# Reordering of the end of the first block (last two attention pairs, gates and y split) and of the rope angle computation across the Tensor, Scalar and Vector engines

A Trainium2 kernel in raw Bass, reviewed for correctness before it was run.

## The reference

~~~python
import math
import jax, jax.numpy as jnp
from jax import lax
import numpy as np
D_MODEL = 2048
BATCH = 1
SEQ = 512
DEPTH = 1
N_MIXERS = 3
HEAD_DIM = 64
N_HEADS = D_MODEL // HEAD_DIM
BRANCH = N_HEADS * HEAD_DIM
N_KV_A = N_HEADS // 8
KV_A = N_KV_A * HEAD_DIM
WINDOW = 128
BLOCK = 128
NORM_EPS = 1e-6
NEG = -1e30
A_COLS = BRANCH + 2 * KV_A + BRANCH
B_COLS = 4 * BRANCH
C_COLS = 4 * BRANCH + N_HEADS
def _n_layers_of(kind):
    return sum(1 for i in range(DEPTH) if i % N_MIXERS == kind)
def _alibi_slopes(n):
    return jnp.asarray(2.0 ** (-8.0 * np.arange(1, n + 1, dtype=np.float32) / n), dtype=jnp.float32)
def rmsnorm(x, g):
    xf = x.astype(jnp.float32)
    r = lax.rsqrt(jnp.mean(xf * xf, axis=-1, keepdims=True) + NORM_EPS)
    return (xf * r * g.astype(jnp.float32)).astype(x.dtype)
def swa_sink_mixer(h, w_in, sinks):
    B, S, _ = h.shape
    nb = S // BLOCK
    G = N_HEADS // N_KV_A
    q, k, v, z = jnp.split(h @ w_in, [BRANCH, BRANCH + KV_A, BRANCH + 2 * KV_A], axis=-1)
    q = q.reshape(B, nb, BLOCK, N_KV_A, G, HEAD_DIM).astype(jnp.float32)
    k = k.reshape(B, nb, BLOCK, N_KV_A, HEAD_DIM).astype(jnp.float32)
    v = v.reshape(B, nb, BLOCK, N_KV_A, HEAD_DIM).astype(jnp.float32)
    def band(a):
        prev = jnp.concatenate([jnp.zeros_like(a[:, :1]), a[:, :-1]], axis=1)
        return jnp.concatenate([prev, a], axis=2)
    kb, vb = band(k), band(v)
    scores = jnp.einsum('bnqhgd,bnkhd->bnhgqk', q, kb) * (HEAD_DIM ** -0.5)
    qi = jnp.arange(BLOCK)[:, None]
    kj = jnp.arange(2 * BLOCK)[None, :]
    dist = (qi + BLOCK - kj).astype(jnp.float32)
    s_pos = jnp.arange(nb)[:, None, None] * BLOCK - BLOCK + kj[None]
    valid = (dist >= 0) & (dist < WINDOW) & (s_pos >= 0)
    slopes = _alibi_slopes(N_HEADS).reshape(N_KV_A, G)
    scores = scores - slopes[:, :, None, None] * dist
    scores = jnp.where(valid[None, :, None, None], scores, NEG)
    sink = sinks.astype(jnp.float32).reshape(N_KV_A, G)
    sink_col = jnp.broadcast_to(sink[None, None, :, :, None, None], scores.shape[:-1] + (1,))
    p = jax.nn.softmax(jnp.concatenate([scores, sink_col], axis=-1), axis=-1)[..., :-1]
    o = jnp.einsum('bnhgqk,bnkhd->bnqhgd', p, vb).reshape(B, S, BRANCH)
    return o, z
def stick_breaking_mixer(h, w_in):
    B, S, _ = h.shape
    nb = S // BLOCK
    q, k, v, z = jnp.split(h @ w_in, 4, axis=-1)
    q = q.reshape(B, nb, BLOCK, N_HEADS, HEAD_DIM).transpose(1, 0, 3, 2, 4).astype(jnp.float32)
    k = k.reshape(B, S, N_HEADS, HEAD_DIM).astype(jnp.float32)
    v = v.reshape(B, S, N_HEADS, HEAD_DIM).astype(jnp.float32)
    s_pos = jnp.arange(S)
    scale = HEAD_DIM ** -0.5
    def block(args):
        qb, n = args
        t_pos = n * BLOCK + jnp.arange(BLOCK)
        logits = jnp.einsum('bhqd,bshd->bhqs', qb, k) * scale
        before = s_pos[None, :] < t_pos[:, None]
        log_fail = jnp.where(before, jax.nn.log_sigmoid(-logits), 0.0)
        incl = lax.cumsum(log_fail, axis=3, reverse=True)
        suffix = jnp.concatenate([incl[..., 1:], jnp.zeros_like(incl[..., :1])], axis=-1)
        a = jnp.where(before, jnp.exp(jax.nn.log_sigmoid(logits) + suffix), 0.0)
        return jnp.einsum('bhqs,bshd->bqhd', a, v)
    o = lax.map(block, (q, jnp.arange(nb)))
    o = o.transpose(1, 0, 2, 3, 4).reshape(B, S, BRANCH)
    return o, z
def forgetting_mixer(h, w_in, b_f):
    B, S, _ = h.shape
    nb = S // BLOCK
    q, k, v, z, f_logit = jnp.split(h @ w_in, [BRANCH, 2 * BRANCH, 3 * BRANCH, 4 * BRANCH], axis=-1)
    log_f = jax.nn.log_sigmoid(f_logit.astype(jnp.float32) + b_f.astype(jnp.float32))
    cum = lax.cumsum(log_f, axis=1).transpose(0, 2, 1)
    q = q.reshape(B, nb, BLOCK, N_HEADS, HEAD_DIM).transpose(1, 0, 3, 2, 4).astype(jnp.float32)
    cq = cum.reshape(B, N_HEADS, nb, BLOCK).transpose(2, 0, 1, 3)
    k = k.reshape(B, S, N_HEADS, HEAD_DIM).astype(jnp.float32)
    v = v.reshape(B, S, N_HEADS, HEAD_DIM).astype(jnp.float32)
    s_pos = jnp.arange(S)
    scale = HEAD_DIM ** -0.5
    def block(args):
        qb, cqb, n = args
        t_pos = n * BLOCK + jnp.arange(BLOCK)
        logits = jnp.einsum('bhqd,bshd->bhqs', qb, k) * scale + cqb[..., :, None] - cum[:, :, None, :]
        causal = s_pos[None, :] <= t_pos[:, None]
        p = jax.nn.softmax(jnp.where(causal, logits, NEG), axis=-1)
        return jnp.einsum('bhqs,bshd->bqhd', p, v)
    o = lax.map(block, (q, cq, jnp.arange(nb)))
    o = o.transpose(1, 0, 2, 3, 4).reshape(B, S, BRANCH)
    return o, z
def first_inputs(seed: int = 0) -> dict:
    key = jax.random.key(seed)
    ks = jax.random.split(key, 12)
    n_a, n_b, n_c = _n_layers_of(0), _n_layers_of(1), _n_layers_of(2)
    f32 = jnp.float32
    nrm = jax.random.normal
    return {
        "x": nrm(ks[0], (BATCH, SEQ, D_MODEL), f32),
        "g_pre": 1.0 + 0.02 * nrm(ks[1], (DEPTH, D_MODEL), f32),
        "g_post": 1.0 + 0.02 * nrm(ks[2], (DEPTH, D_MODEL), f32),
        "w_in_a": nrm(ks[3], (n_a, D_MODEL, A_COLS), f32) * D_MODEL ** -0.5,
        "w_out_a": nrm(ks[4], (n_a, BRANCH, D_MODEL), f32) * BRANCH ** -0.5,
        "sinks_a": 0.5 * nrm(ks[5], (n_a, N_HEADS), f32),
        "w_in_b": nrm(ks[6], (n_b, D_MODEL, B_COLS), f32) * D_MODEL ** -0.5,
        "w_out_b": nrm(ks[7], (n_b, BRANCH, D_MODEL), f32) * BRANCH ** -0.5,
        "w_in_c": nrm(ks[8], (n_c, D_MODEL, C_COLS), f32) * D_MODEL ** -0.5,
        "b_f_c": 1.0 + 5.0 * jax.random.uniform(ks[9], (n_c, N_HEADS), f32),
        "w_out_c": nrm(ks[10], (n_c, BRANCH, D_MODEL), f32) * BRANCH ** -0.5,
    }
def first_block(x, g_pre, g_post, w_in_a, w_out_a, sinks_a, w_in_b, w_out_b, w_in_c, b_f_c, w_out_c):
    for i in range(DEPTH):
        kind, j = i % N_MIXERS, i // N_MIXERS
        h = rmsnorm(x, g_pre[i])
        if kind == 0:
            o, z = swa_sink_mixer(h, w_in_a[j], sinks_a[j])
            w_out = w_out_a[j]
        elif kind == 1:
            o, z = stick_breaking_mixer(h, w_in_b[j])
            w_out = w_out_b[j]
        else:
            o, z = forgetting_mixer(h, w_in_c[j], b_f_c[j])
            w_out = w_out_c[j]
        y = (o.astype(z.dtype) * jax.nn.silu(z)) @ w_out
        x = x + rmsnorm(y, g_post[i])
    return x
DEPTH_2 = 2
MEM_TOKENS = 256
EPS = 1e-6
ROPE_THETA = 10000.0
Q_BLOCK = 128
MLA_HEADS = D_MODEL // 256
QK_NOPE_DIM = 128
QK_ROPE_DIM = 64
QK_HEAD_DIM = QK_NOPE_DIM + QK_ROPE_DIM
V_HEAD_DIM = 128
Q_LORA_RANK = D_MODEL // 4
KV_LORA_RANK = D_MODEL // 8
MLA_WIDTH = MLA_HEADS * V_HEAD_DIM
CONV_WIDTH = D_MODEL // 4
CONV_K = 3
MEM_HEADS = 4
MEM_HEAD_DIM = D_MODEL // 16
MEM_WIDTH = MEM_HEADS * MEM_HEAD_DIM
MIX_WIDTH = MLA_WIDTH + CONV_WIDTH + MEM_WIDTH
IN_SPLITS = (Q_LORA_RANK, KV_LORA_RANK, QK_ROPE_DIM, CONV_WIDTH, CONV_WIDTH, CONV_WIDTH, MEM_WIDTH, MIX_WIDTH)
IN_COLS = Q_LORA_RANK + KV_LORA_RANK + QK_ROPE_DIM + 3 * CONV_WIDTH + MEM_WIDTH + MIX_WIDTH
def rmsnorm_2(x, g):
    x32 = x.astype(jnp.float32)
    y = x32 * lax.rsqrt(jnp.mean(x32 * x32, axis=-1, keepdims=True) + EPS)
    return (y * g.astype(jnp.float32)).astype(x.dtype)
def rope_tables(positions):
    inv_freq = 1.0 / (ROPE_THETA ** (jnp.arange(0, QK_ROPE_DIM, 2, dtype=jnp.float32) / QK_ROPE_DIM))
    ang = positions.astype(jnp.float32)[..., None] * inv_freq
    return jnp.cos(ang), jnp.sin(ang)
def apply_rope(x, cos, sin):
    half = x.shape[-1] // 2
    x32 = x.astype(jnp.float32)
    x1, x2 = x32[..., :half], x32[..., half:]
    return jnp.concatenate([x1 * cos - x2 * sin, x2 * cos + x1 * sin], axis=-1).astype(x.dtype)
def split_cols(z):
    idx = list(np.cumsum(IN_SPLITS)[:-1])
    return jnp.split(z, idx, axis=-1)
def mla_attention(q, k, v):
    b, s, h, dq = q.shape
    nb = s // Q_BLOCK
    scale = QK_HEAD_DIM ** -0.5
    qb = q.reshape(b, nb, Q_BLOCK, h, dq).transpose(1, 0, 2, 3, 4)
    def block(qi):
        sc = jnp.einsum('bqhd,bkhd->bhqk', qi, k).astype(jnp.float32) * scale
        p = jax.nn.softmax(sc, axis=-1).astype(v.dtype)
        return jnp.einsum('bhqk,bkhd->bqhd', p, v)
    o = lax.map(block, qb)
    return o.transpose(1, 0, 2, 3, 4).reshape(b, s, h * V_HEAD_DIM)
def short_gated_conv(gb, gc, xin, w):
    u = gc * xin
    up = jnp.pad(u, ((0, 0), (1, 1), (0, 0)))
    conv = up[:, :-2] * w[0] + up[:, 1:-1] * w[1] + up[:, 2:] * w[2]
    return gb * conv
def memory_attention(q, mem_n, w_mk, w_mv):
    b, m, _ = mem_n.shape
    mk = (mem_n @ w_mk).reshape(b, m, MEM_HEADS, MEM_HEAD_DIM)
    mv = (mem_n @ w_mv).reshape(b, m, MEM_HEADS, MEM_HEAD_DIM)
    sc = jnp.einsum('bshd,bmhd->bhsm', q, mk).astype(jnp.float32) * (MEM_HEAD_DIM ** -0.5)
    p = jax.nn.softmax(sc, axis=-1).astype(mv.dtype)
    o = jnp.einsum('bhsm,bmhd->bshd', p, mv)
    return o.reshape(b, q.shape[1], MEM_WIDTH)
def second_inputs(seed: int = 0) -> dict:
    key = jax.random.key(seed)
    ks = jax.random.split(key, 16)
    f32 = jnp.float32
    def w(k, shape, fan_in):
        return jax.random.normal(k, shape, f32) * (fan_in ** -0.5)
    def gain(k, shape):
        return 1.0 + 0.02 * jax.random.normal(k, shape, f32)
    x = jax.random.normal(ks[0], (BATCH, SEQ, D_MODEL), f32)
    mem = jax.random.normal(ks[1], (BATCH, MEM_TOKENS, D_MODEL), f32)
    offset = jax.random.randint(ks[2], (BATCH, 1), 0, 4096, dtype=jnp.int32)
    positions = (offset + jnp.arange(SEQ, dtype=jnp.int32)[None, :]).astype(jnp.int32)
    return {
        "x": x,
        "mem": mem,
        "positions": positions,
        "pre_norm_g": gain(ks[3], (DEPTH_2, D_MODEL)),
        "w_in": w(ks[4], (DEPTH_2, D_MODEL, IN_COLS), D_MODEL),
        "q_norm_g": gain(ks[5], (DEPTH_2, Q_LORA_RANK)),
        "w_uq": w(ks[6], (DEPTH_2, Q_LORA_RANK, MLA_HEADS * QK_HEAD_DIM), Q_LORA_RANK),
        "kv_norm_g": gain(ks[7], (DEPTH_2, KV_LORA_RANK)),
        "w_ukv": w(ks[8], (DEPTH_2, KV_LORA_RANK, MLA_HEADS * (QK_NOPE_DIM + V_HEAD_DIM)), KV_LORA_RANK),
        "conv_w": w(ks[9], (DEPTH_2, CONV_K, CONV_WIDTH), CONV_K),
        "mem_norm_g": gain(ks[10], (DEPTH_2, D_MODEL)),
        "w_mk": w(ks[11], (DEPTH_2, D_MODEL, MEM_WIDTH), D_MODEL),
        "w_mv": w(ks[12], (DEPTH_2, D_MODEL, MEM_WIDTH), D_MODEL),
        "w_o": w(ks[13], (DEPTH_2, MIX_WIDTH, D_MODEL), MIX_WIDTH),
        "post_norm_g": gain(ks[14], (DEPTH_2, D_MODEL)),
    }
def second_block(x, mem, positions, pre_norm_g, w_in, q_norm_g, w_uq, kv_norm_g, w_ukv, conv_w,
              mem_norm_g, w_mk, w_mv, w_o, post_norm_g):
    b, s, _ = x.shape
    cos, sin = rope_tables(positions)
    for l in range(DEPTH_2):
        h = rmsnorm_2(x, pre_norm_g[l])
        z = h @ w_in[l]
        q_lat, kv_lat, k_pe, gb, gc, xin, q_mem, gate = split_cols(z)
        q = (rmsnorm_2(q_lat, q_norm_g[l]) @ w_uq[l]).reshape(b, s, MLA_HEADS, QK_HEAD_DIM)
        q = jnp.concatenate([q[..., :QK_NOPE_DIM],
                             apply_rope(q[..., QK_NOPE_DIM:], cos[:, :, None, :], sin[:, :, None, :])], axis=-1)
        kv = (rmsnorm_2(kv_lat, kv_norm_g[l]) @ w_ukv[l]).reshape(b, s, MLA_HEADS, QK_NOPE_DIM + V_HEAD_DIM)
        k_nope, v = kv[..., :QK_NOPE_DIM], kv[..., QK_NOPE_DIM:]
        k_pe = apply_rope(k_pe, cos, sin)
        k = jnp.concatenate([k_nope, jnp.broadcast_to(k_pe[:, :, None, :], (b, s, MLA_HEADS, QK_ROPE_DIM))], axis=-1)
        a_out = mla_attention(q, k, v)
        c_out = short_gated_conv(gb, gc, xin, conv_w[l])
        mem_n = rmsnorm_2(mem, mem_norm_g[l])
        m_out = memory_attention(q_mem.reshape(b, s, MEM_HEADS, MEM_HEAD_DIM), mem_n, w_mk[l], w_mv[l])
        y = jnp.concatenate([a_out, c_out, m_out], axis=-1) * jax.nn.silu(gate)
        o = y @ w_o[l]
        x = x + rmsnorm_2(o, post_norm_g[l])
    return x
def setup_inputs(seed=0):
    out = dict(first_inputs(seed))
    for name, value in second_inputs(seed + 1).items():
        if name != "x":
            out[name + "_2"] = value
    return out
def reference(
    x, g_pre, g_post, w_in_a, w_out_a, sinks_a, w_in_b, w_out_b, w_in_c, b_f_c, w_out_c, mem_2,
    positions_2, pre_norm_g_2, w_in_2, q_norm_g_2, w_uq_2, kv_norm_g_2, w_ukv_2, conv_w_2,
    mem_norm_g_2, w_mk_2, w_mv_2, w_o_2, post_norm_g_2,
):
    x = first_block(
        x, g_pre, g_post, w_in_a, w_out_a, sinks_a, w_in_b, w_out_b, w_in_c, b_f_c, w_out_c,
    )
    return second_block(
        x, mem_2, positions_2, pre_norm_g_2, w_in_2, q_norm_g_2, w_uq_2, kv_norm_g_2, w_ukv_2,
        conv_w_2, mem_norm_g_2, w_mk_2, w_mv_2, w_o_2, post_norm_g_2,
    )
_drawn_inputs = setup_inputs
def setup_inputs(seed=0):
    import zlib
    import numpy as np
    out = dict(_drawn_inputs(seed))
    spreads = {}
    factors = {'q_norm_g_2': 8.0, 'kv_norm_g_2': 8.0, 'mem_norm_g_2': 8.0, 'post_norm_g_2': 3.068}
    for name, (base, spread) in spreads.items():
        noise = np.random.default_rng([zlib.crc32(name.encode()), seed]).standard_normal(out[name].shape)
        drawn = base * np.exp(spread * noise) if base else spread * noise
        out[name] = __import__('jax').numpy.asarray(drawn.astype(out[name].dtype))
    for name, factor in factors.items():
        out[name] = (out[name] * factor).astype(out[name].dtype)
    return out
~~~

## The kernel before

This version passed the check below.

Parts that the change does not touch are left out, as marked.

~~~python
def build(nc, xT, memT, mem, pos, gains, gain_row, sinks, consts, window, w1, w2, out):
    from contextlib import ExitStack
    import numpy as np
    import concourse.bass as bass
    from concourse import mybir
    F32, F32R, I32 = mybir.dt.float32, mybir.dt.float32r, mybir.dt.int32
    ACT = mybir.ActivationFunctionType
    ALU = mybir.AluOpType
    AX = mybir.AxisListType
    P = 128
    D, S, MEM = 2048, 512, 256
    KT, TB, MB = D // P, S // P, MEM // P
    EPS = 1e-6
    CW = KT * P
    HD, PAIRS, KVH = 64, 16, 4
    HALVES = (slice(0, HD), slice(HD, 2 * HD))
    PAIR1 = 4
    N1 = PAIR1 + 2 * PAIRS
    LAYERS, MLA, MH, CT = 2, 8, 4, 4
    WO, MEMORY, QL, KVL, KPE, CONV, QM, HEAD = 0, 16, 25, 29, 31, 32, 44, 48
    N2 = HEAD + 3 * MLA
    KEYS, VALUES, MVT = (1, 3, 5, 7), (8, 0, 2, 4, 6), (4, 3, 3, 3, 3)
    MEMS = (5, 4)
    MW = [MVT[VALUES.index(n)] * 512 if n in VALUES else CW for n in range(len(KEYS + VALUES))]
    QRT, KVRT = 4, 2
    QW = (2 * P, P)
    UK = [QRT * w for w in QW]
    UV = UK[0] + KVRT * P
    HW = (UV + KVRT * 2 * P, UK[1] + KVRT * P)
    MLA_SCALE, MEM_SCALE = (128 + 64) ** -0.5, P ** -0.5
    PRE1, POST, MEMG, GL, GN = 0, 16, 64, 96, 34
    PRE, QG, KVG, TAP = 0, 16, 20, 22
    IDENT, ONES, SLOPE, FREQ, PHASE, SIGN, C_COLS = 0, 128, 256, 288, 289, 290, 291
    TWO_PI, PI = float(2 * np.pi), float(np.float32(np.pi))
    TURN_A = 6.28125
    TURN_B = float(np.round((TWO_PI - TURN_A) * 2 ** 20) / 2 ** 20)
    TURN_C = TWO_PI - TURN_A - TURN_B
# ... lines 38 to 50 left out
    A, B = PAIRS - 2, PAIRS - 1
    q_a, q_b, z_a, z_b = chunk1(PAIR1, A), chunk1(PAIR1 + 1, A), chunk1(PAIR1, B), chunk1(PAIR1 + 1, B)
    wo_first = chunk1(PAIR1 + 2, B)
    X_PARTS = (slice(0, 2), slice(2, 4), slice(4, 8), slice(8, 12), slice(12, 16))
    FIRST = (slice(0, 512), slice(512, 1024), slice(1024, 2048))
    POSTN, PREN, QN, KVN = 2, 3, 4, 5
    def norm_no(l, which):
        return l * 4 + which
    SQ_LAYER = KT + KT + QRT + KVRT
    QUADS, BLK = P // 32, 32
    SEEN = 2 * TB - 1
    T1 = QUADS * 2 * SEEN * BLK
    ODD = KT // 2
    HT = 2
    CG = D // 512
    XR = 3
    SQUARES = (10, 11, 12, 13, 8, 9, 14, 15, 0, 1, 2, 3, 4, 5, 6, 7)
    FIRST_SQUARES = SQUARES[:2]
    STORE_FIRST, STORE_LAST = (5, 6), (4, 7, 0, 1, 2, 3)
    EARLY = 5
    SPLIT_AT = (0, 1, 3, 4, 6, 7, 9, 10)
# ... lines 72 to 76 left out
    turned_dram = nc.dram_tensor("turned", (P, T1), F32, kind="Internal").ap()
    residual = nc.dram_tensor("residual", (LAYERS + 1, P, KT * S), F32, kind="Internal").ap()\
        .rearrange("l p c -> p l c")
    ctx = ExitStack()
    with ctx:
# ... lines 82 to 148 left out
        acc = [ctx.enter_context(nc.psum_tensor(f"acc{s}", [P, 512], F32)) for s in range(2)]
        ov = [ctx.enter_context(nc.psum_tensor(f"ov{s}", [P, 512], F32)) for s in range(2)]
        sc = ctx.enter_context(nc.psum_tensor("sc", [P, 2048], F32))
# ... lines 152 to 167 left out
        def sem(name):
            return ctx.enter_context(nc.semaphore(name))
# ... lines 170 to 292 left out
        def _(pool):
# ... lines 294 to 323 left out
            with pool.Fori(0, KVH // 2) as n:
                for j in range(2):
                    with pool.Fori(0, PAIRS // KVH) as m:
# ... lines 327 to 330 left out
                        for done, half_ in enumerate(HALVES):
                            pool.wait_ge(kcur_done, i * 3 + done + 1)
                            settle()
                            pool.tensor_copy(k_lo[half_, P:P + S], k_lo_all[HALVES[j], tile(n)]).then_inc(kcur_done, 1)
                        pool.wait_ge(kcur_done, i * 3 + 3)
                        settle()
                        pool.wait_ge(v_in, 1)
                        pool.wait_ge(values1, i + 1)
                        settle()
                        for half_ in HALVES:
# ... lines 341 to 369 left out
        def _(pe):
# ... lines 371 to 382 left out
            def features_low_last(c, x_hi, x_lo):
# ... lines 384 to 393 left out
                ins.then_inc(chunk_done, 1)
            def features(c, x_hi, x_lo, meanwhile=(), last_reader=False):
                begin(c)
                for k in range(KT):
# ... lines 398 to 423 left out
            def features_behind_x(c, d, before):
# ... lines 425 to 440 left out
                ins.then_inc(chunk_done, 1)
            def rows(c, at, tiles, to, x_hi, x_lo, n, meanwhile=()):
                pe.wait_ge(lo_done, c.n + 1)
                cols = CW // tiles
                for b in range(n // P):
                    for pause, other in meanwhile:
                        if b == pause:
                            other()
                    for j in range(tiles):
                        w, x = tile(j, cols), slice((at + j) * n + b * P, (at + j) * n + (b + 1) * P)
                        ins = passes(to(b), hi[c.slot][:, w], lo[c.slot][:, w], x_hi[:, x], x_lo[:, x],
                                     at + j == 0, at + j == KT - 1, True)
                ins.then_inc(chunk_done, 1)
            def rows_low_last(c, tiles, to, x_hi, x_lo, n, meanwhile):
                pe.wait_ge(hi_done, c.n + 1)
                cols = CW // tiles
                for low_ in range(2):
                    if low_:
                        pe.wait_ge(lo_done, c.n + 1)
                    for b in range(n // P):
                        for pause, other in meanwhile:
                            if (low_, b) == pause:
                                other()
                        for j in range(tiles):
                            w, x = tile(j, cols), slice(j * n + b * P, j * n + (b + 1) * P)
                            if low_:
                                ins = pe.matmul(to(b), x_hi[:, x], lo[c.slot][:, w], start=False, stop=False)
# ... lines 468 to 471 left out
            def sums(count_on, squares, of=sqacc):
                pe.wait_ge(count_on, squares)
                for b in range(TB):
                    ins = pe.matmul(ov[0][:, b:b + 1], of[:, tile(b, P)], ones[:, 0:1], start=True, stop=True)
                ins.then_inc(sums_done, 1)
            def spread(no, to, n=S, diag=dg):
# ... lines 478 to 484 left out
            features_first()
            rows_low_last(chunk1(2), KT // 2, lambda b: bank(b, 256), h_hi, h_lo, S,
                          (((1, 1), first_sums),))
            rows(chunk1(3), KT // 2, KT // 2, lambda b: bank(b, 256), h_hi, h_lo, S, ((1, lambda: spread(0, ov[0][:, :])),))
            def scores_first(i):
                pe.wait_ge(q_split, i + 1)
                pe.wait_ge(kcur_done, i * 3 + 3)
                for b in range(TB):
                    for par in range(2):
                        to = bank(2 * par + b // 2, 256, b % 2 * 256)
                        q, k = tile(par * TB + b, P), slice(b * P, b * P + 256)
                        pe.matmul(to, q1[:, q], k_hi[:, k], start=True, stop=False)
                        ins = pe.matmul(to, q1[:, q], k_lo[:, k], start=False, stop=True)
                ins.then_inc(scores1, 1)
            def values_first(i):
                pe.wait_ge(pt1_in, i * (QUADS * 16) + QUADS * 16)
                pe.wait_ge(vcur_done, i * 2 + 2)
                pe.wait_ge(y1, i + 1)
                for kb in range(TB):
                    at, n = 2 * kb * BLK, (2 if kb < TB - 1 else 1) * BLK
                    for par, rows_ in enumerate(HALVES):
                        to = ov[par][rows_, kb * P:kb * P + QUADS * n].rearrange("p (b a i) -> p a b i", a=QUADS, i=BLK)
                        src = pt1[:, 0:T1].rearrange("p (a n x) -> p a n x", a=QUADS, n=2)[:, :, par, at:at + n]
                        src = src.rearrange("p a (b i) -> p a b i", i=BLK)
                        ins = pe.matmul(to, vcur[:, kb * P + par * HD:kb * P + (par + 1) * HD], src,
                                        start=kb == 0, stop=kb == TB - 1, skip_group_check=True)
                ins.then_inc(values1, 1)
            def pair(i, first):
                features(chunk1(PAIR1, i), h_hi, h_lo,
                         meanwhile=[(9, lambda: spread(1, ov[1][:, 0:MEM], MEM, zt))] if first else [])
                features(chunk1(PAIR1 + 1, i), h_hi, h_lo,
                         meanwhile=[(6, lambda: scores_first(i))] if first else
                         [(6, lambda: scores_first(i)), (10, lambda: values_first(i - 1))])
            pair(0, True)
            with pe.Fori(1, A) as i:
                pair(i, False)
            features(q_a, h_hi, h_lo)
            features(q_b, h_hi, h_lo, meanwhile=[(6, lambda: scores_first(A)), (10, lambda: values_first(A - 1))])
            features(z_a, h_hi, h_lo, meanwhile=[(12, lambda: scores_first(B))])
            features(z_b, h_hi, h_lo, meanwhile=[(3, lambda: values_first(A))], last_reader=True)
            def high(c, k, first):
                pe.matmul(acc[c.slot][:, :], hi[c.slot][:, tile(k, P)], h_hi[:, tile(k)], start=first, stop=False)
                pe.matmul(acc[c.slot][:, :], hi[c.slot][:, tile(k, P)], h_lo[:, tile(k)], start=False, stop=False)
            def low(c, k, last):
                return pe.matmul(acc[c.slot][:, :], lo[c.slot][:, tile(k, P)], h_hi[:, tile(k)], start=False, stop=last)
            def features_behind_y(l, p, before, last_values, values_at):
                c, d, lag, more = chunk2(l, p), chunk2(l, p + 1), KT // 2, 3
                begin(c)
                for k in range(KT - 1):
                    if k == values_at:
                        last_values()
                    pe.wait_ge(y_done, before + (k + 1))
                    k_tile(c, k, h_hi, h_lo, k == 0, False)
                    if k == lag:
                        pe.wait_ge(hi_done, d.n + 1)
                        pe.wait_ge(evacuated[d.slot], d.accs)
                    if k >= lag:
                        high(d, k - lag, k == lag)
                for k in range(KT - 1 - lag, KT - 1 - lag + more):
                    high(d, k, False)
# ... lines 545 to 552 left out
            def out_product(l):
                with pe.Fori(1, KT // 2) as i:
                    for p in range(2):
                        features(chunk2(l, WO + p, i, 2), h_hi, h_lo)
            features_behind_y(0, WO, 0, lambda: values_first(B), 11)
            for l in range(LAYERS):
                out_product(l)
                def memory_keys(c, to, pause=0, meanwhile=None):
                    ch = chunk2(l, MEMORY + KEYS[c])
                    pe.wait_ge(lo_done, ch.n + 1)
                    for k in range(KT):
                        if k == pause and meanwhile is not None:
                            meanwhile()
                        w, x = tile(k, P), tile(k, MEM)
                        ins = passes(to, hi[ch.slot][:, w], lo[ch.slot][:, w], m_hi[:, x], m_lo[:, x], k == 0, k == KT - 1)
                    ins.then_inc(chunk_done, 1)
                def memory_values(c):
# ... lines 570 to 572 left out
                    for b in range(MB):
                        for j in range(MVT[c]):
                            k = sum(MVT[:c]) + j
                            w, x = tile(j), slice(k * MEM + b * P, k * MEM + (b + 1) * P)
                            ins = passes(bank(2 + b), hi[ch.slot][:, w], lo[ch.slot][:, w], m_hi[:, x], m_lo[:, x],
                                         first and j == 0, last and j == MVT[c] - 1, True)
                    ins.then_inc(chunk_done, 1)
                pe.wait_ge(m_done, l * ODD + ODD)
                memory_values(1)
                sums(added, sq_no(l, PREN) + 2)
                memory_keys(0, ov[1][:, 0:MEM], 12, lambda: spread(norm_no(l, POSTN), bank(0)))
                memory_values(2)
                memory_keys(1, ov[1][:, MEM:2 * MEM])
                memory_values(3)
                memory_keys(2, bank(1, MEM))
# ... lines 588 to 591 left out
                features_low_last(chunk2(l, QL + 2), h_hi, h_lo)
                features(chunk2(l, QL + 3), h_hi, h_lo, meanwhile=[(12, lambda: sums(added, sq_no(l, QN) + 2))])
                def spread_prenorm():
                    pe.wait_ge(mk_in, l * 2 + 2)
                    spread(norm_no(l, PREN), bank(1))
                features(chunk2(l, KVL), h_hi, h_lo, meanwhile=[(8, spread_prenorm)])
                sums(added, sq_no(l, KVN) + 2, qacc)
                features(chunk2(l, KVL + 1), h_hi, h_lo)
                spread(norm_no(l, QN), bank(0))
                features(chunk2(l, KPE), h_hi, h_lo)
                sums(added, sq_no(l, KVN) + (KVRT + 2), qacc)
                with pe.Fori(0, CT // 2) as i:
                    for j in range(6):
                        features(chunk2(l, CONV + j, i, 6), h_hi, h_lo)
                spread(norm_no(l, KVN), bank(1))
                def scores_mem(c):
# ... lines 608 to 620 left out
                def values_mem(c):
# ... lines 622 to 624 left out
                    for k in range(MB):
                        w = slice(k * 512 + c * P, k * 512 + (c + 1) * P)
                        ins = passes(ov[0][:, :], mv_hi[:, w], mv_lo[:, w], ptm_hi[:, tile(k)], ptm_lo[:, tile(k)],
                                     k == 0, k == MB - 1)
                    ins.then_inc(values_m, 1)
                features(chunk2(l, QM), h_hi, h_lo)
                for c in range(1, MH):
                    features(chunk2(l, QM + c), h_hi, h_lo,
# ... lines 633 to 755 left out
        def _(act):
            def split(c, width=CW):
                act.wait_ge(loaded[c.slot], (c.uses + 1) * 16)
                if c.back is not None:
                    act.wait_ge(chunk_done, c.n + (1 - c.back))
                act.activation(hi[c.slot][:, 0:width], raw[c.slot][:, 0:width], ACT.Copy).then_inc(hi_done, 1)
            def multiplied(c):
                act.wait_ge(chunk_done, c.n + 1)
            def square(src, no, slot):
                act.wait_ge(added, no + 1)
                act.activation(sq[:, tile(slot)], src, ACT.Square).then_inc(squared, 1)
            def y_hi_tile(t):
                act.activation(h_hi[:, tile(t)], g[:, tile(t)], ACT.Copy).then_inc(y_hi_done, 1)
            act.wait_ge(gains_in, 16)
# ... lines 770 to 798 left out
            act.wait_ge(memrows_in, 32)
            for b, rows_ in enumerate((memrow0, memrow1)):
                ins = act.activation(rows_[:, :], rows_[:, :], ACT.Square, accum_out=ss[:, b:b + 1])
            ins.then_inc(mem_ss, 1)
            act.wait_ge(mem_ss, 1)
            split(chunk1(PAIR1))
            for c in range(2):
                act.wait_ge(evacuated[chunk1(c).slot], 2)
                for j in range(2):
                    for half_ in range(2):
                        ins = act.activation(k_hi_all[HALVES[half_], tile(2 * c + j)], kt[HALVES[j], tile(c)], ACT.Copy)
                ins.then_inc(k_hi_in, 1)
            multiplied(chunk1(3))
            for b in range(TB):
                ins = act.activation(vall[:, tile(b, 256)], bank(b, 256), ACT.Copy, scale=r_rows[:, b:b + 1])
            ins.then_inc(v_in, 1)
            def q_hi(i, qc):
                act.wait_ge(evacuated[qc.slot], qc.accs + 1)
                act.wait_ge(scores1, i + 1)
                for par, half_ in enumerate(HALVES):
                    ins = act.activation(q1[half_, tile(par)], qt[half_, :], ACT.Copy)
                ins.then_inc(q_hi_done, 1)
            def exps_first(i):
                for par in range(2):
# ... lines 823 to 826 left out
                    act.activation(es[:, tile(par, TB)], es[:, tile(par, TB)], ACT.Exp).then_inc(exp1, 1)
            def tanh_first(i, zc, first=False):
                act.wait_ge(evacuated[zc.slot], zc.accs + 1)
                if not first:
                    act.wait_ge(sg_done, i)
                act.activation(tz, zt[:, :], ACT.Tanh, scale=0.5).then_inc(tanh1, 1)
            def pair(i, first):
                qc, zc = chunk1(PAIR1, i), chunk1(PAIR1 + 1, i)
                split(zc)
                q_hi(i, qc)
                split(chunk1(PAIR1 + 2, i))
                exps_first(i)
                tanh_first(i, zc, first)
            pair(0, True)
            act.wait_ge(r_done, 2)
            act.activation(r_mem[:, :], ov[1][:, 0:MEM], ACT.Copy).then_inc(r_mem_done, 1)
            with act.Fori(1, A) as i:
                pair(i, False)
            split(q_b)
            q_hi(A, q_a)
            split(z_a)
            exps_first(A)
            split(z_b)
            q_hi(B, q_b)
            exps_first(B)
            split(wo_first)
            tanh_first(A, z_a)
            def early_y_hi_tiles(gates):
                act.wait_ge(h_half_read, gates)
                for t in range(EARLY):
                    y_hi_tile(t)
            def y_hi_tiles(nxt, last_ready):
                for t in range(EARLY, KT // 2):
                    y_hi_tile(t)
                split(nxt)
                with act.Fori(KT // 2, KT - 1) as t:
                    y_hi_tile(t)
                last_ready()
                y_hi_tile(KT - 1)
            act.wait_ge(x_stored, 16)
            act.wait_ge(y1, EARLY + 1)
            early_y_hi_tiles(1)
            tanh_first(B, z_b)
            act.wait_ge(y1, PAIRS)
            act.wait_ge(chunk_done, N1)
            y_hi_tiles(chunk2(0, WO + 1), lambda: act.wait_ge(y1, PAIRS + 1))
            def reload_residual(l, w):
                slot = w % XR
                act.dma_start(xr[:, tile(slot, 2 * S)], residual[:, col(l), tile(w, 2 * S)]).then_inc(residual_in[slot], 16)
            def output_tile(l, t, slot, c, nxt, width=CW):
                if nxt is not None:
                    split(nxt, width)
                multiplied(c)
                square(acc[c.slot][:, :], t + sq_no(l, POSTN), slot)
                act.activation(g[:, tile(t)], acc[c.slot][:, :], ACT.Copy).then_inc(evacuated[c.slot], 1)
            def m_hi_pair(l, w):
                act.wait_ge(m_normed, l * KT + (w * 2 + 2))
                act.activation(m_hi[:, tile(w)], area[:, tile(w)], ACT.Copy).then_inc(m_hi_done, 1)
            def output(l):
                output_tile(l, 0, 0, chunk2(l, WO), None)
                output_tile(l, 1, 1, chunk2(l, WO + 1), chunk2(l, WO + 2))
                m_hi_pair(l, 0)
                with act.Fori(1, KT // 2 - 1) as i:
                    for j in range(2):
                        output_tile(l, i * 2 + j, j, chunk2(l, WO + j, i, 2), chunk2(l, WO + j + 1, i, 2))
                    m_hi_pair(l, i)
                m_hi_pair(l, ODD - 1)
                if l == 0:
                    act.wait_ge(angle_done, 1)
                    act.activation(cs[:, :], cs[:, :], ACT.Sin).then_inc(sin_done, 1)
                output_tile(l, KT - 2, 0, chunk2(l, WO + KT - 2), chunk2(l, WO + KT - 1))
                output_tile(l, KT - 1, 1, chunk2(l, WO + KT - 1), chunk2(l, MEMORY), MW[0])
            for l in range(LAYERS):
                output(l)
# ... lines 901 to 939 left out
                for n in range(2, KT):
                    square(g[:, tile(SQUARES[n])], sq_no(l, PREN) + n, n % 2)
                memory_keys(0, ov[1][:, :])
                memory_keys(1, bank(1))
                act.activation(mv[:, :], sc[:, 1024:2048], ACT.Copy)
# ... lines 945 to 997 left out
                def head(i, j, first=False, last=False):
# ... lines 999 to 1015 left out
                    if j == 0:
                        act.wait_ge(rot_link, l * MLA + (i * 2 + 2))
                    act.activation(qr[HALVES[j], :], rot[HALVES[j], :], ACT.Copy).then_inc(qr_hi_done, 1)
                    split(gb)
                    act.wait_ge(evacuated[ga.slot], ga.accs + 1)
                    act.activation(tz, sg, ACT.Tanh, scale=0.5).then_inc(tanh2, 1)
                    if last:
                        split(chunk2(l, N2 + WO))
# ... lines 1024 to 1049 left out
                act.sem_inc(waited, 1)
                y_hi_tiles(chunk2(l, N2 + WO + 1), lambda: act.wait_ge(y_a, l * MLA + (MLA + 1)))
            def row_squares(cg):
                for b in range(TB):
# ... lines 1054 to 1064 left out
        def _(dve):
# ... lines 1066 to 1090 left out
            def token_norm(no, link, count, features_):
                dve.wait_ge(sums_done, count)
                norm(no, link, features_, ov[0][:, 0:TB])
            def latent_norm(no, link, count, features_):
                dve.wait_ge(sums_done, count)
                link.then(dve.tensor_tensor(nt, ov[0][:, 0:TB], r_sq, ALU.mult))
                dve.tensor_scalar(ms, nt, 1.0 / features_, EPS, ALU.mult, ALU.add).then_inc(ms_done, 1)
                newton(no, link)
                link.then(dve.tensor_tensor(r, r, r_rows, ALU.mult))
                diagonal()
            def norm_links(l, which):
                return Links(norm_link, l * 21 + (8, 12, 17, 23, 29)[which - 2])
            def normed(to, src, gain, r_b):
                return dve.scalar_tensor_tensor(to, src, gain, r_b, ALU.mult, ALU.mult)
            for m in dve_from_one:
                dve.sem_inc(m, 1)
# ... lines 1107 to 1148 left out
            dve.wait_ge(r_done, 1)
            dve.tensor_copy(r_x[:, :], ov[0][:, :]).then_inc(r_x_in, 1)
            dve.wait_ge(r_x_in, 1)
            for c in range(2):
# ... lines 1153 to 1155 left out
                    .then_inc(evacuated[ch.slot], 2)
            dve.wait_ge(mem_ss, 1)
            norm(1, Links(norm_link, 4), D, ss, MB, zt)
            for c in range(2):
                dve.wait_ge(k_hi_in, c + 1)
                for j, half_ in enumerate(HALVES):
                    ins = dve.tensor_tensor(k_lo_all[half_, tile(c)], kt[half_, tile(c)],
                                            k_hi_all[half_, tile(2 * c + j)].bitcast(F32), ALU.subtract)
                ins.then_inc(k_lo_in, 1)
            def softmax_front(i):
                dve.wait_ge(scores1, i + 2)
                for par in range(2):
                    link = Links(soft1_link, i * 12 + par * 3)
                    half_, part = tile(par, 1024), tile(par, TB)
                    sink = snk[:, col(i * 2 + par)]
                    link.then(dve.scalar_tensor_tensor(prob1[:, half_], win[:, :], cst[:, col(i * 2 + (SLOPE + par))], sc[:, half_],
                                                       ALU.mult, ALU.add))
                    link.then(dve.tensor_reduce(mx[:, part], prob1[:, half_].rearrange("p (n k) -> p n k", n=TB), AX.X, ALU.max))
                    link.then(dve.tensor_scalar(mx[:, part], mx[:, part], sink, None, ALU.max))
                    dve.tensor_scalar(es[:, part], mx[:, part], -1.0, sink, ALU.mult, ALU.add)
                    dve.tensor_scalar(nm[:, part], mx[:, part], -1.0, None, ALU.mult).then_inc(shift1, 1)
            def softmax_back(i):
                for par in range(2):
                    link = Links(soft1_link, i * 12 + (6 + par * 3))
                    part = tile(par, TB)
                    dve.wait_ge(exp1, i * 2 + (par + 1))
                    link.then(dve.tensor_tensor(ls[:, part], ls[:, part], es[:, part], ALU.add))
                    link.then(dve.reciprocal(rl[:, part], ls[:, part]))
                    for n in range(par * TB, par * TB + TB):
                        ins = dve.tensor_scalar(prob1[:, tile(n, 256)], prob1[:, tile(n, 256)], rl[:, n:n + 1], None, ALU.mult)
                    link.then(ins)
                    if par == 0:
                        dve.wait_ge(values1, i + 1)
                    dve.transpose(pt1[:, 0:T1].rearrange("p (a n s i) -> p n s a i", a=QUADS, n=2, s=SEEN)[:, par],
                                  prob1[:, par * 1024 + P:(par + 1) * 1024].rearrange("p (s a j) -> p s a j", s=SEEN, a=QUADS))\
                        .then_inc(turned1, 1)
            def y_first(i):
                dve.wait_ge(values1, i + 2)
                dve.wait_ge(sg_done, i + 1)
                for par in range(2):
                    rows_ = slice(HD * par, HD * par + HD)
                    ins = dve.scalar_tensor_tensor(g[rows_, tile(i)], ov[par][rows_, :], 0.5, sg[rows_, :], ALU.mult, ALU.mult)
                ins.then_inc(y1, 1)
            def q(i, qc):
                dve.wait_ge(chunk_done, qc.n + 1)
                dve.scalar_tensor_tensor(qt[:, :], acc[qc.slot][:, :], HD ** -0.5, r_x[:, :], ALU.mult, ALU.mult)\
                    .then_inc(evacuated[qc.slot], 1)
                dve.wait_ge(q_hi_done, i + 1)
                for par, half_ in enumerate(HALVES):
                    ins = dve.tensor_tensor(q1[HALVES[1 - par], tile(par)], qt[half_, :], q1[half_, tile(par)].bitcast(F32),
                                            ALU.subtract)
                ins.then_inc(q_split, 1)
            def gate_first(i, zc, meanwhile=None):
                dve.wait_ge(chunk_done, zc.n + 1)
                dve.tensor_tensor(zt[:, :], acc[zc.slot][:, :], r_x[:, :], ALU.mult).then_inc(evacuated[zc.slot], 1)
                if meanwhile is not None:
                    meanwhile()
                dve.wait_ge(tanh1, i + 1)
                dve.scalar_tensor_tensor(sg, tz, 1.0, zt[:, :], ALU.add, ALU.mult).then_inc(sg_done, 1)
            def pair(i, first):
                zc = chunk1(PAIR1 + 1, i)
                split(zc)
                q(i, chunk1(PAIR1, i))
                split(chunk1(PAIR1 + 2, i))
                softmax_front(i)
                if not first:
                    y_first(i - 1)
                softmax_back(i)
                gate_first(i, zc)
            def y_lo_tile(t, count):
                dve.wait_ge(y_hi_done, count)
                dve.tensor_tensor(h_lo[:, tile(t)], g[:, tile(t)], h_hi[:, tile(t)].bitcast(F32),
                                  ALU.subtract).then_inc(y_done, 1)
            dve.wait_ge(window_in, 32)
            pair(0, True)
            dve.wait_ge(x_stored, 16)
            with dve.Fori(1, A) as i:
                pair(i, False)
            split(q_b)
            q(A, q_a)
            split(z_a)
            softmax_front(A)
            y_first(A - 1)
            softmax_back(A)
            q(B, q_b)
            split(z_b)
            softmax_front(B)
            softmax_back(B)
            split(wo_first)
            gate_first(A, z_a)
            y_first(A)
            for t in range(EARLY - 1):
                y_lo_tile(t, t + 1)
            gate_first(B, z_b, lambda: y_lo_tile(EARLY - 1, EARLY))
            def y_lo_tiles(before, nxt, last, split_at=KT):
                for t in range(EARLY, KT):
                    if t == split_at:
                        split(nxt)
                    if t == min(split_at, KT - 4):
                        last()
                    y_lo_tile(t, before + (t + 1))
                if split_at == KT:
                    split(nxt)
            y_lo_tiles(0, chunk2(0, WO + 1), lambda: y_first(PAIRS - 1))
            def m_normed_pair(l, w):
                for n in range(2):
                    x = tile(w * 2 + n, MEM)
                    normed(area[:, x], area[:, x], gn[:, col(l * KT + (w * 2 + n) + MEMG)], r_mem[:, :]).then_inc(m_normed, 1)
            def m_lo_pair(l, w):
                dve.wait_ge(m_hi_done, l * ODD + (w + 1))
                dve.tensor_tensor(m_lo[:, tile(w)], area[:, tile(w)], m_hi[:, tile(w)].bitcast(F32),
                                  ALU.subtract).then_inc(m_done, 1)
            rope = Links(rope_link, 0)
            def angles():
                ang, kf, tmp = cs[:, :], zt[:, :], dg[:, :]
                dve.wait_ge(pos_in, 16)
                rope.then(dve.tensor_copy(ang, posi[:, :]))
                rope.then(dve.tensor_scalar(ang, ang, cst[:, FREQ:FREQ + 1], None, ALU.mult))
                rope.then(dve.tensor_scalar(turns[:, :], ang, 1 / TWO_PI, None, ALU.mult))
                rope.then(dve.tensor_copy(kf, turns[:, :]))
                for part in (TURN_A, TURN_B, TURN_C):
                    rope.then(dve.scalar_tensor_tensor(ang, kf, -part, ang, ALU.mult, ALU.add))
                rope.then(dve.tensor_scalar(ang, ang, cst[:, PHASE:PHASE + 1], None, ALU.add))
                for op, past, turn in ((ALU.is_gt, PI, -TWO_PI), (ALU.is_lt, -PI, TWO_PI)):
                    rope.then(dve.tensor_scalar(tmp, ang, past, turn, op, ALU.mult))
                    rope.then(dve.tensor_tensor(ang, ang, tmp, ALU.add))
                below_pi = float(np.nextafter(np.float32(np.pi), np.float32(0)))
                dve.tensor_scalar(ang, ang, below_pi, -below_pi, ALU.min, ALU.max).then_inc(angle_done, 1)
            def output(l):
                split(chunk2(l, WO + 2))
                dve.wait_ge(memory_in, l * 16 + 16)
                m_normed_pair(l, 0)
                m_normed_pair(l, 1)
                if l == 0:
                    angles()
                with dve.Fori(1, KT // 2 - 1) as i:
                    split(chunk2(l, WO + 1, i, 2))
                    m_normed_pair(l, i + 1)
                    split(chunk2(l, WO + 2, i, 2))
                    m_lo_pair(l, i - 1)
                split(chunk2(l, WO + KT - 1))
                m_lo_pair(l, ODD - 2)
                m_lo_pair(l, ODD - 1)
                if l == 0:
                    dve.wait_ge(sin_done, 1)
                    rope.then(dve.tensor_scalar(cs[:, :], cs[:, :], cst[:, SIGN:SIGN + 1], None, ALU.mult))
                split(chunk2(l, MEMORY), MW[0])
            dve.wait_ge(r_mem_done, 1)
            def x_scaled(t, l):
                normed(g[:, tile(t)], g[:, tile(t)], gn[:, col(l * KT + (t + POST))], bank(0)).then_inc(scaled, 1)
            for l in range(LAYERS):
                output(l)
                split(chunk2(l, MEMORY + 1), MW[1])
                for c in (chunk2(l, QL), chunk2(l, QL + 1)):
                    dve.wait_ge(evacuated[c.slot], c.accs)
                token_norm(norm_no(l, POSTN), norm_links(l, POSTN), l * 4 + 2, D)
# ... lines 1312 to 1384 left out
                dve.wait_ge(kr_hi_done, l + 1)
                for half_ in HALVES:
                    ins = dve.tensor_tensor(kr_lo[half_, :], rot[0:64, :], kr_hi[0:64, :].bitcast(F32), ALU.subtract)
                ins.then_inc(evacuated[kc.slot], 1)
# ... lines 1389 to 1431 left out
                for c in range(MH):
                    no, ch = l * MH + (c + 1), chunk2(l, QM + c)
                    link = Links(soft_m_link, l * (2 * MH) + 2 * c)
                    def mem_out(c):
                        dve.wait_ge(values_m, l * MH + (c + 1))
                        dve.tensor_copy(g[:, tile(CT + c)], ov[0][:, :]).then_inc(om_done, 1)
                    if c > 0:
                        split(chunk2(l, QM + c + 1))
# ... lines 1440 to 1455 left out
                def y_head(no, t):
                    dve.wait_ge(values2, no + 1)
                    dve.scalar_tensor_tensor(g[:, tile(t)], ov[0][:, :], 0.5, sg, ALU.mult, ALU.mult).then_inc(y_a, 1)
                def rotate_pair(src, link):
                    for half_ in HALVES:
# ... lines 1461 to 1466 left out
                def head(i, j, first=False, last=False):
# ... lines 1468 to 1499 left out
                    dve.wait_ge(chunk_done, ga.n + 1)
                    dve.tensor_tensor(sg, acc[ga.slot][:, :], r_h, ALU.mult).then_inc(evacuated[ga.slot], 1)
                    dve.wait_ge(tanh2, no * 2 - 1)
                    dve.scalar_tensor_tensor(sg, tz, 1.0, sg, ALU.add, ALU.mult)
# ... lines 1504 to 1585 left out
def kernel(**inputs):
# ... lines 1587 to 1590 left out
    P, D, S, MEM, KT = 128, 2048, 512, 256, 16
# ... lines 1592 to 1666 left out
    for name, x in arrays.items():
        send[name + "_dram"] = np.ascontiguousarray(x)
        aps.append(nc.dram_tensor(name + "_dram", x.shape, mybir.dt.from_np(x.dtype), kind="ExternalInput").ap())
    out = nc.dram_tensor("out_dram", (P, KT * S), mybir.dt.float32, kind="ExternalOutput").ap()
# ... lines 1671 to 1675 left out
~~~

## The change

The change shortens the hand-over from the last two attention pairs to the first output product. The Scalar and Vector engines produce the high and low parts of y for tiles whose inputs are already final, while the gates and values of pairs 14 and 15 are still on their way. The scaling of the last q moves into the middle of the previous softmax, so the last scores can be issued at tile 10 instead of tile 12. The rope angles move ahead of the wait for the memory tokens so that they fill idle Vector time.

~~~diff
--- before.py
+++ after.py
@@ -519,9 +519,9 @@
             with pe.Fori(1, A) as i:
                 pair(i, False)
             features(q_a, h_hi, h_lo)
             features(q_b, h_hi, h_lo, meanwhile=[(6, lambda: scores_first(A)), (10, lambda: values_first(A - 1))])
-            features(z_a, h_hi, h_lo, meanwhile=[(12, lambda: scores_first(B))])
+            features(z_a, h_hi, h_lo, meanwhile=[(10, lambda: scores_first(B))])
             features(z_b, h_hi, h_lo, meanwhile=[(3, lambda: values_first(A))], last_reader=True)
             def high(c, k, first):
                 pe.matmul(acc[c.slot][:, :], hi[c.slot][:, tile(k, P)], h_hi[:, tile(k)], start=first, stop=False)
                 pe.matmul(acc[c.slot][:, :], hi[c.slot][:, tile(k, P)], h_lo[:, tile(k)], start=False, stop=False)
@@ -849,9 +849,8 @@
             split(z_b)
             q_hi(B, q_b)
             exps_first(B)
             split(wo_first)
-            tanh_first(A, z_a)
             def early_y_hi_tiles(gates):
                 act.wait_ge(h_half_read, gates)
                 for t in range(EARLY):
                     y_hi_tile(t)
@@ -863,14 +862,21 @@
                     y_hi_tile(t)
                 last_ready()
                 y_hi_tile(KT - 1)
             act.wait_ge(x_stored, 16)
-            act.wait_ge(y1, EARLY + 1)
+            act.wait_ge(y1, A + 1)
             early_y_hi_tiles(1)
+            tanh_first(A, z_a)
+            for t in range(EARLY, KT // 2):
+                y_hi_tile(t)
+            split(chunk2(0, WO + 1))
             tanh_first(B, z_b)
-            act.wait_ge(y1, PAIRS)
             act.wait_ge(chunk_done, N1)
-            y_hi_tiles(chunk2(0, WO + 1), lambda: act.wait_ge(y1, PAIRS + 1))
+            for t in range(KT // 2, A):
+                y_hi_tile(t)
+            for t in (A, B):
+                act.wait_ge(y1, t + 2)
+                y_hi_tile(t)
             def reload_residual(l, w):
                 slot = w % XR
                 act.dma_start(xr[:, tile(slot, 2 * S)], residual[:, col(l), tile(w, 2 * S)]).then_inc(residual_in[slot], 16)
             def output_tile(l, t, slot, c, nxt, width=CW):
@@ -1173,9 +1179,9 @@
                     link.then(dve.tensor_reduce(mx[:, part], prob1[:, half_].rearrange("p (n k) -> p n k", n=TB), AX.X, ALU.max))
                     link.then(dve.tensor_scalar(mx[:, part], mx[:, part], sink, None, ALU.max))
                     dve.tensor_scalar(es[:, part], mx[:, part], -1.0, sink, ALU.mult, ALU.add)
                     dve.tensor_scalar(nm[:, part], mx[:, part], -1.0, None, ALU.mult).then_inc(shift1, 1)
-            def softmax_back(i):
+            def softmax_back(i, meanwhile=None):
                 for par in range(2):
                     link = Links(soft1_link, i * 12 + (6 + par * 3))
                     part = tile(par, TB)
                     dve.wait_ge(exp1, i * 2 + (par + 1))
@@ -1188,24 +1194,31 @@
                         dve.wait_ge(values1, i + 1)
                     dve.transpose(pt1[:, 0:T1].rearrange("p (a n s i) -> p n s a i", a=QUADS, n=2, s=SEEN)[:, par],
                                   prob1[:, par * 1024 + P:(par + 1) * 1024].rearrange("p (s a j) -> p s a j", s=SEEN, a=QUADS))\
                         .then_inc(turned1, 1)
+                    if par == 0 and meanwhile is not None:
+                        meanwhile()
+            def y_half(i, par):
+                rows_ = HALVES[par]
+                return dve.scalar_tensor_tensor(g[rows_, tile(i)], ov[par][rows_, :], 0.5, sg[rows_, :], ALU.mult, ALU.mult)
             def y_first(i):
                 dve.wait_ge(values1, i + 2)
                 dve.wait_ge(sg_done, i + 1)
-                for par in range(2):
-                    rows_ = slice(HD * par, HD * par + HD)
-                    ins = dve.scalar_tensor_tensor(g[rows_, tile(i)], ov[par][rows_, :], 0.5, sg[rows_, :], ALU.mult, ALU.mult)
-                ins.then_inc(y1, 1)
-            def q(i, qc):
+                y_half(i, 0)
+                y_half(i, 1).then_inc(y1, 1)
+            def q_scaled(qc):
                 dve.wait_ge(chunk_done, qc.n + 1)
                 dve.scalar_tensor_tensor(qt[:, :], acc[qc.slot][:, :], HD ** -0.5, r_x[:, :], ALU.mult, ALU.mult)\
                     .then_inc(evacuated[qc.slot], 1)
+            def q_low(i):
                 dve.wait_ge(q_hi_done, i + 1)
                 for par, half_ in enumerate(HALVES):
                     ins = dve.tensor_tensor(q1[HALVES[1 - par], tile(par)], qt[half_, :], q1[half_, tile(par)].bitcast(F32),
                                             ALU.subtract)
                 ins.then_inc(q_split, 1)
+            def q(i, qc):
+                q_scaled(qc)
+                q_low(i)
             def gate_first(i, zc, meanwhile=None):
                 dve.wait_ge(chunk_done, zc.n + 1)
                 dve.tensor_tensor(zt[:, :], acc[zc.slot][:, :], r_x[:, :], ALU.mult).then_inc(evacuated[zc.slot], 1)
                 if meanwhile is not None:
@@ -1235,19 +1248,35 @@
             q(A, q_a)
             split(z_a)
             softmax_front(A)
             y_first(A - 1)
-            softmax_back(A)
-            q(B, q_b)
+            softmax_back(A, lambda: q_scaled(q_b))
+            q_low(B)
             split(z_b)
             softmax_front(B)
             softmax_back(B)
             split(wo_first)
-            gate_first(A, z_a)
-            y_first(A)
-            for t in range(EARLY - 1):
+            def y_while_a():
+                for t in range(3):
+                    y_lo_tile(t, t + 1)
+            def y_while_b():
+                for t in range(4, 10):
+                    y_lo_tile(t, t + 1)
+                dve.wait_ge(values1, A + 2)
+                y_half(A, 0)
+                y_lo_tile(10, 11)
+                y_half(A, 1).then_inc(y1, 1)
+                y_lo_tile(11, 12)
+            gate_first(A, z_a, y_while_a)
+            dve.wait_ge(sg_done, A + 1)
+            y_lo_tile(3, 4)
+            gate_first(B, z_b, y_while_b)
+            for t in (12, 13):
                 y_lo_tile(t, t + 1)
-            gate_first(B, z_b, lambda: y_lo_tile(EARLY - 1, EARLY))
+            y_first(B)
+            for t in (A, B):
+                y_lo_tile(t, t + 1)
+            split(chunk2(0, WO + 1))
             def y_lo_tiles(before, nxt, last, split_at=KT):
                 for t in range(EARLY, KT):
                     if t == split_at:
                         split(nxt)
@@ -1255,9 +1284,8 @@
                         last()
                     y_lo_tile(t, before + (t + 1))
                 if split_at == KT:
                     split(nxt)
-            y_lo_tiles(0, chunk2(0, WO + 1), lambda: y_first(PAIRS - 1))
             def m_normed_pair(l, w):
                 for n in range(2):
                     x = tile(w * 2 + n, MEM)
                     normed(area[:, x], area[:, x], gn[:, col(l * KT + (w * 2 + n) + MEMG)], r_mem[:, :]).then_inc(m_normed, 1)
@@ -1282,13 +1310,13 @@
                 below_pi = float(np.nextafter(np.float32(np.pi), np.float32(0)))
                 dve.tensor_scalar(ang, ang, below_pi, -below_pi, ALU.min, ALU.max).then_inc(angle_done, 1)
             def output(l):
                 split(chunk2(l, WO + 2))
+                if l == 0:
+                    angles()
                 dve.wait_ge(memory_in, l * 16 + 16)
                 m_normed_pair(l, 0)
                 m_normed_pair(l, 1)
-                if l == 0:
-                    angles()
                 with dve.Fori(1, KT // 2 - 1) as i:
                     split(chunk2(l, WO + 1, i, 2))
                     m_normed_pair(l, i + 1)
                     split(chunk2(l, WO + 2, i, 2))
~~~

## The check

The check is the build for the chip, then a run in the instruction-level simulator with its race detector on. The run must end, and the outputs must be finite and agree with the reference within bounds. The ways it can end:

A. it passes
B. a data race: two accesses to the same memory (SBUF, PSUM or DRAM) that nothing orders, a PSUM bank conflict among them
C. a semaphore race: a wait that different increments can meet, or an increment or clear that is not ordered with a wait and can change what the wait sees
D. deadlock or hang: instructions wait on each other for ever, whether the build finds the cycle, the simulator stops, or the run times out
E. NaN or inf turns up in an output or on the way
F. wrong values: finite, but they differ from the reference by more than the check allows
G. a read of memory that was never written or still holds another tile's data, or an access out of bounds
H. the build refuses the kernel: no space, an operand or instruction that the hardware rules do not allow, or a check of the builder such as low-precision accumulation
I. the chip stops the program with an error

## The review, before the run

Constants: A = 14, B = 15, N1 = 36. The chunks are q_a 32, q_b 33, z_a 34, z_b 35, wo_first 36, and the next output chunk is 37. `y1` and `scores1` start at 1, as the waits imply, so `y_first(i)` leaves `y1` at i+2.

**h_hi and h_lo overwritten while z_b reads them.** This is the least trusted place. Scalar now writes tiles 5 to 7 after `h_half_read` but before `act.wait_ge(chunk_done, N1)`; before the change only tiles 0 to 4 came that early. It is safe if the increment follows the matmuls of tile 7 in `features(z_b, ..., last_reader=True)`. That line is not shown. The name and the bound `range(EARLY, KT // 2)` both point to half of 16. In addition, `y_lo_tile` waits `y_hi_done`, so h_lo inherits the order. Tiles 8 to 15 follow `chunk_done` 36.

**y1 and g.** Scalar waits `y1 >= A + 1` = 15, so `y_first(13)` is done and tiles 0 to 13 of g are final. Tiles 14 and 15 wait 16 and 17. `y_half(A, 1).then_inc(y1, 1)` gives 16 and `y_first(B)` gives 17. The increment sits on the second half only, as before. Each y_lo read of g is ordered through Scalar by `y_hi_done`.

**Counts.** `y_hi_done` rises 5, 3, 6, 2 = 16 in tile order. The y_lo tiles run 0–2, 3, 4–9, 10, 11, 12–13, 14–15, also 16 and in order, so PE's `y_done >= k + 1` names the right tile.

**Deadlock, traced.**
- `q_scaled(q_b)` waits `chunk_done` 34. Inside q_b, PE needs `values_first(13)`, which Vector has already seen finish in `y_first(A - 1)`.
- `q_low(B)` waits `q_hi_done` 16. Scalar needs `evacuated` from `q_scaled` and `scores1` 16, and both are done.
- `scores_first(B)` at k = 10 needs `q_split` 16 from `q_low(B)`, which does not need z_a to finish.
- Vector's y_lo 0–2 need Scalar's y_hi 0–2, which precede `tanh_first(A)`. That tanh needs the zt written before `y_while_a`.
- y_lo 8 and 9 need y_hi after `tanh_first(B)`, whose zt and `sg_done` 15 are already issued.
- PE at k = 8 needs `hi_done` 38 from Scalar's earlier `split(chunk2(0, WO + 1))` and the evacuation of z_b. Both precede.
- PE's `values_first(B)` before k = 11 needs `y_done` 11 and `y1` 16. `y_while_b` supplies both before anything waits on `values1` 17.

**sc.** `scores_first(B)` overwrites sc after `q_split` 16. Vector issues that after `softmax_front(A)`, whose sc reads are linked.

**qt and q1.** qt is rewritten after `q_low(A)`, which had itself waited for Scalar's `q_hi(A)`. `q_low(B)` reads qt after a trip through Scalar. The Trainium skill's page on VectorE says that a read after a write on the same engine needs a semaphore, and this trip supplies one. q1 waits `scores1` 16.

**zt, tz, sg.** `dve.wait_ge(sg_done, A + 1)` stands before the second zt write and before `y_half(A, ...)` reads sg. `tanh_first(B)` waits `sg_done` 15 before overwriting tz. sg for B is written after the y_half reads on the same engine, as the pair loop already does.

**ov.** `values_first(B)` waits `y1` 16, after both halves for A are read. `y_half(A, 0)` waits `values1` 16 first.

**Weights.** hi[1] for chunk 37 waits for chunk 35 through `c.back`. Vector splits 37 after all y_lo tiles, as before.

**angles().** It has its own `pos_in` wait, and its scratch zt and dg are long read. `split(chunk2(l, WO + 2))` still stands in front, so Scalar has passed the first output tile. cs and turns stay live beside area, so they should not need `memory_in`. `angle_done` comes earlier, which is harmless.

**Links, shapes and numerics.** The `soft1_link` numbers are untouched, since `q_scaled` uses none. `HALVES[par]` equals the old slice. Each value is computed from the same operands and the accumulation order within each bank is unchanged.

Chances: A 87, B 6, C 1, D 3, E 0.5, F 1, G 0.5, H 0.5, I 0.5.
Forecast: A

## The result

The version failed with a data race.

~~~text
RaceCondition: Single-core race (core 0)
WRITE(sq_71) without proper synchronization with prior op READ(sq_71) which is DVE instruction #591, but this WRITE is only synchronized with DVE instructions through #584.
Prior Instruction I-10194 : DVE TensorScalarPtr wait:S[values1]>=16 out=[dt.float32@g_57_set+7168:[[8192, 64], [1, 512]]] in=[dt.float32@ov0_set:[[512, 64], [1, 512]], 0.5, dt.float32@sq_71_set+512:[[1024, 64], [1, 512]]] op0=AluOpType.mult reverse0=False op1=AluOpType.mult reverse1=False apply_transpose=False is_tensor_scalar_addr=False is_scalar_tensor_tensor=True is_tensor_tensor_scan=False negate_second_output=False 
Current Instruction I-10201 : DVE TensorScalarPtr wait:S[tanh1]>=16 out=[dt.float32@sq_71_set+512:[[1024, 128], [1, 512]]] in=[dt.float32@sq_71_set:[[1024, 128], [1, 512]], 1, dt.float32@zt_65_set:[[512, 128], [1, 512]]] op0=AluOpType.add reverse0=False op1=AluOpType.mult reverse1=False apply_transpose=False is_tensor_scalar_addr=False is_scalar_tensor_tensor=True is_tensor_tensor_scan=False negate_second_output=False  update:S[sg_done]++1
~~~

## The repair

A later version passed the same check. Against the failing version:

~~~diff
--- before.py
+++ after.py
@@ -1260,18 +1260,19 @@
                     y_lo_tile(t, t + 1)
             def y_while_b():
                 for t in range(4, 10):
                     y_lo_tile(t, t + 1)
                 dve.wait_ge(values1, A + 2)
                 y_half(A, 0)
                 y_lo_tile(10, 11)
                 y_half(A, 1).then_inc(y1, 1)
                 y_lo_tile(11, 12)
+                dve.wait_ge(y1, A + 2)
             gate_first(A, z_a, y_while_a)
             dve.wait_ge(sg_done, A + 1)
             y_lo_tile(3, 4)
             gate_first(B, z_b, y_while_b)
             for t in (12, 13):
                 y_lo_tile(t, t + 1)
             y_first(B)
             for t in (A, B):
                 y_lo_tile(t, t + 1)
~~~

## Why

**The two accesses.** The reported read is `y_half(A, 0)`. Its output `g_57_set+7168` is tile 7168 / 512 = 14 = A, its PSUM input is `ov0`, and it waits for `values1` 16 = A + 2. Its last input is `sq_71_set+512`, which is `sg`. The reported write is the last line of `gate_first(B, z_b, y_while_b)`: `dve.scalar_tensor_tensor(sg, tz, 1.0, zt[:, :], ALU.add, ALU.mult).then_inc(sg_done, 1)`. It waits for `tanh1` 16 = B + 1. It overwrites the `sg` of pair A with that of pair B.

**What orders the write.** Its own wait is `dve.wait_ge(tanh1, i + 1)`. The increment comes from `tanh_first(B, z_b)` on Scalar, which first waits `evacuated[zc.slot]` and `sg_done`. The later of these two Vector points is the `evacuated` increment on Vector's own write of `zt` at the top of `gate_first(B)`. So `tanh1` 16 carries Vector's progress up to that `zt` write and no further.

**The arithmetic.** `gate_first` issues the `zt` write, then `meanwhile()`, then the wait on `tanh1`. Here `meanwhile` is `y_while_b`. Its first six compute instructions are `y_lo_tile` 4 to 9, followed by `y_half(A, 0)`. If the `zt` write is #584, the six are #585 to #590 and `y_half(A, 0)` is #591. These are the two numbers in the message, with waits carried on the instructions as the printed `wait:` fields show.

`y_half(A, 1)` reads the other half of `sg` still later, so the same edge does not cover it either. The `y_hi_done` waits inside `y_lo_tile` do not help. Up to tile 11, Scalar has not waited for any Vector point after the `zt` write of B; its wait for `y1` 16 comes only before tile 14.

**Why the earlier version passed.** There `y_first(A)` stood before `gate_first(B, ...)`. The reads of `sg` preceded the `zt` write, and the chain from `evacuated` through `tanh_first` to `tanh1` covered them. The `pair` loop has the same shape: `y_first(i - 1)` runs before `gate_first(i, zc)`. The change moved the reads into `meanwhile`, behind the increment that had protected them. The buffer and the program order on Vector stayed correct, but the semaphore chain no longer reached the reads.

**The repair.** It adds one line, `dve.wait_ge(y1, A + 2)`, at the end of `y_while_b`. After `y_first(13)`, `y1` is 15. Only `y_half(A, 1).then_inc(y1, 1)` makes it 16, and `y_first(B)` makes it 17 later. Vector therefore waits for the second half's completion before the `sg` write. The first half carries no increment, but it stands earlier in the same engine's order. The checker counts synchronization as a prefix of that order ("through #584"), and the repaired version passed.

This is a real edge between reads and write, not a change to the check. No other line differs, so the remaining reordering of q, the y tiles, the scores and the angles needed no correction to pass this check.

**Not settled.** The numbering of single instructions is inferred from the matching difference of seven. The detector stopped at the first pair, so whether it would also have reported `y_half(A, 1)` is not run.

## On a chip

Probably only the checker objects, but this was not run on a chip. The Trainium skill's TensorE page calls VectorE's queue strict FIFO, and in the code two `y_lo_tile` calls and `y_half(A, 1)` stand between the reported read and the write. The stale data that its VectorE page measured between Vector instructions came from reads after writes, so for a write after a read this stays an inference.

## The review in hindsight

The review reached the right pair of accesses and closed it wrongly: "sg for B is written after the y_half reads on the same engine, as the pair loop already does." Program order on Vector was taken as sufficient, and the likeness to the loop was not checked.

In the loop, `y_first(i - 1)` precedes the `zt` write in `gate_first`, so `tanh1` covers the reads. In the changed code `y_while_b` runs as `meanwhile`, after that `zt` write and its `evacuated` increment. Asking which Vector instruction `tanh1` 16 proves complete would have shown the gap from printed lines alone.

The same review named a semaphore trip for the read of `qt` after its write on Vector, but named none for the write of `sg` after its reads. It put its least trust in `h_hi` and `h_lo`, and gave B a chance of 6.

## What to carry to other kernels

When work is moved past an instruction that carries a semaphore increment, list every access that relied on that increment and check that some later wait still covers it. An indirect chain through another engine says nothing by itself about instructions that the first engine issues after the increment that starts the chain. Treat reuse of a buffer between compute instructions on one engine like any other reuse under this detector: name the wait or explicit drain that orders the overwrite after the last read. Before relying on a comparison with an existing loop, check that the reads and the increment stand in the same order in both.
